# A change to a kernel

A Trainium2 kernel in raw Bass. Each change is traced through the code before it is run; then its result is given, and at the end why.

## The inputs

From the reference program:

~~~python
D_MODEL = 1024
BATCH = 1
SEQ = 1024
DEPTH = 2
N_META = 16
CHUNK = 64
META_PAD = CHUNK - N_META
D_MIX = D_MODEL
LRU_WIDTH = D_MIX // 2
LRU_HEADS = 8
LRU_HEAD_DIM = LRU_WIDTH // LRU_HEADS
LRU_C = 8.0
CONV_WIDTH = 4
CONV_LEFT = 2
CONV_RIGHT = CONV_WIDTH - 1 - CONV_LEFT
GLA_WIDTH = D_MIX - LRU_WIDTH
GLA_HEADS = 4
GLA_DV = GLA_WIDTH // GLA_HEADS
GLA_DK = GLA_DV // 2
GLA_RANK = 16
GLA_GATE_NORM = 16.0
D_FF = 4 * D_MODEL
EPS = 1e-6
IN_WIDTHS = [LRU_WIDTH, LRU_WIDTH,
             GLA_HEADS * GLA_DK, GLA_HEADS * GLA_DK,
             GLA_WIDTH, GLA_WIDTH,
             GLA_RANK, GLA_RANK]
D_IN = int(sum(IN_WIDTHS))
IN_SPLITS = [int(s) for s in np.cumsum(IN_WIDTHS)[:-1]]
kernel_name = "bidir_hymba_rglru_gla_block"
_drawn_inputs = setup_inputs
def setup_inputs(seed: int = 0) -> dict:
    key = jax.random.key(seed)
    ks = iter(jax.random.split(key, 40))
    nrm = lambda shape, scale: jax.random.normal(next(ks), shape, jnp.float32) * scale
    gain = lambda shape: 1.0 + nrm(shape, 0.05)
    def lam(shape):
        u = jax.random.uniform(next(ks), shape, jnp.float32, 0.9, 0.999)
        s = u ** (1.0 / LRU_C)
        return jnp.log(s) - jnp.log1p(-s)
    L = DEPTH
    return {
        "x": nrm((BATCH, SEQ, D_MODEL), 1.0),
        "meta_tokens": nrm((N_META, D_MODEL), 1.0),
        "norm_mix_pre": gain((L, D_MODEL)),
        "norm_mix_post": gain((L, D_MODEL)),
        "norm_mlp_pre": gain((L, D_MODEL)),
        "norm_mlp_post": gain((L, D_MODEL)),
        "w_in": nrm((L, D_MODEL, D_IN), D_MODEL ** -0.5),
        "conv_w": nrm((L, CONV_WIDTH, LRU_WIDTH), CONV_WIDTH ** -0.5),
        "conv_b": nrm((L, LRU_WIDTH), 0.01),
        "lru_wa_f": nrm((L, LRU_HEADS, LRU_HEAD_DIM, LRU_HEAD_DIM), LRU_HEAD_DIM ** -0.5),
        "lru_ba_f": nrm((L, LRU_WIDTH), 0.01),
        "lru_wx_f": nrm((L, LRU_HEADS, LRU_HEAD_DIM, LRU_HEAD_DIM), LRU_HEAD_DIM ** -0.5),
        "lru_bx_f": nrm((L, LRU_WIDTH), 0.01),
        "lru_lambda_f": lam((L, LRU_WIDTH)),
        "lru_wa_b": nrm((L, LRU_HEADS, LRU_HEAD_DIM, LRU_HEAD_DIM), LRU_HEAD_DIM ** -0.5),
        "lru_ba_b": nrm((L, LRU_WIDTH), 0.01),
        "lru_wx_b": nrm((L, LRU_HEADS, LRU_HEAD_DIM, LRU_HEAD_DIM), LRU_HEAD_DIM ** -0.5),
        "lru_bx_b": nrm((L, LRU_WIDTH), 0.01),
        "lru_lambda_b": lam((L, LRU_WIDTH)),
        "gla_wg_f": nrm((L, GLA_RANK, GLA_HEADS * GLA_DK), GLA_RANK ** -0.5),
        "gla_bg_f": nrm((L, GLA_HEADS * GLA_DK), 0.1),
        "gla_wg_b": nrm((L, GLA_RANK, GLA_HEADS * GLA_DK), GLA_RANK ** -0.5),
        "gla_bg_b": nrm((L, GLA_HEADS * GLA_DK), 0.1),
        "gla_head_norm": gain((L, GLA_WIDTH)),
        "w_out": nrm((L, D_MIX, D_MODEL), D_MIX ** -0.5),
        "w_mlp_up": nrm((L, D_MODEL, D_FF), D_MODEL ** -0.5),
        "w_mlp_down": nrm((L, D_FF, D_MODEL), D_FF ** -0.5),
    }
def setup_inputs(seed=0):
    import zlib
    import numpy as np
    out = dict(_drawn_inputs(seed))
    spreads = {}
    factors = {'lru_ba_f': 51.006,
     'lru_bx_f': 34.426,
     'lru_ba_b': 47.313,
     'lru_bx_b': 31.446,
     'gla_bg_f': 3.101,
     'gla_bg_b': 3.131}
    for name, (base, spread) in spreads.items():
        noise = np.random.default_rng([zlib.crc32(name.encode()), seed]).standard_normal(out[name].shape)
        drawn = base * np.exp(spread * noise) if base else spread * noise
        out[name] = __import__('jax').numpy.asarray(drawn.astype(out[name].dtype))
    for name, factor in factors.items():
        out[name] = (out[name] * factor).astype(out[name].dtype)
    return out
~~~

## The kernel

This version passes the check below. Parts that the changes do not touch are left out, as marked.

~~~python
import concourse.bass as bass
from concourse import mybir
from contextlib import ExitStack
from dataclasses import dataclass
L = 2
D = 1024
N_META, SEQ = 16, 1024
NT = N_META + SEQ
NB, BN = 3, 348
NP = NB * BN
KT = D // 128
LW, LT = 512, 4
# ... lines 13 to 15 left out
F_TILES, GROUPS, GT = 32, 8, 4
# ... lines 17 to 19 left out
U_OUT, U_MLP = 20, 28
UNITS = U_MLP + 8 * GROUPS
PAIRS = UNITS // 2
# ... lines 23 to 33 left out
J_O, J_MLP = 44, 52
NJ = J_MLP + 12 * GROUPS
SET_JOBS = ((NJ + 1) // 2, NJ // 2)
MIDDLE = GROUPS - 2
SKIPPED = 8 * MIDDLE
COUNTED_UNITS, COUNTED_PAIRS, COUNTED_TILES = UNITS - SKIPPED, PAIRS - SKIPPED // 2, F_TILES - GT * MIDDLE
PRODUCTS, OPERANDS, WEIGHT_SUMS = 7, 14, 8
(UP_A11, UP_S1, UP_S2, UP_S4, UP_S3, UP_A12, UP_A22,
 DN_S4, DN_S3, DN_A11, DN_S1, DN_S2, DN_A12, DN_A22) = range(OPERANDS)
W_SLOT = (0, 1, 2, 0, 1, 2, 0, 1, 2, 0, 1, 2, 0, 1)
W_RAW = (0, 2, 0, 2, 1, 3, 2, 2, 0, 2, 1, 3, 0, 2)
SUM_UP_S1, SUM_UP_S3, SUM_UP_S2, SUM_UP_S4, SUM_DN_S1, SUM_DN_S3, SUM_DN_S2, SUM_DN_S4 = range(WEIGHT_SUMS)
RAW_LOADS = (3, 2, 5, 2)
Q_A11, Q_A21, Q_A22, Q_A12 = range(4)
UP_1, UP_5, UP_6, UP_3, UP_7, UP_2, UP_4 = range(PRODUCTS)
T1, T2, T3, T4 = range(4)
T_LOADS = (3, 3, 2)
X_B22, X_T3, X_B11, X_T1, X_T2, X_B21, X_T4 = range(PRODUCTS)
# ... lines 52 to 57 left out
def j_down(g, m): return J_MLP + 12 * g + GT + m
PRE_MIX, POST_MIX, PRE_MLP, POST_MLP, NEXT_PRE_MIX = range(5)
LATE = ((2, 4), (3, KT))
BANKS = 2 * NB
NX, QT = NB * KT // 2, KT // 2
SQ_RING = 3
FIRST = 3
X_PER = LT + HEADS + 2 * NX
ROW_PARTS = ((0, 4), (6, 4), (4, 2))
# ... lines 67 to 90 left out
FULL, LAST, TAIL = Tokens(NB, BN, 0, NT), Tokens(2, 512, N_META, SEQ), Tokens(4, 256, N_META, SEQ)
# ... lines 92 to 113 left out
def units_before_last(): return U_MLP + 8
@dataclass(frozen=True)
class Halves:
# ... lines 117 to 123 left out
    def jobs(self):
# ... lines 125 to 132 left out
    def parts(self):
# ... lines 134 to 145 left out
    def place(self, n):
        return n + 1 - (n > self.frees_a) - (n > self.frees_b)
HALVES = (Halves(520, 1, (4, 6, 0, 2, 6, 0, 2, 4) + 5 * (0, 2, 4, 6), 25, 26, 0),
# ... lines 149 to 153 left out
def trunk_kernel(nc, x_in, w_units, w_zg, w_gates, w_decay, params, h_out):
# ... lines 155 to 160 left out
    with ctx:
# ... lines 162 to 183 left out
        def at(name, shape, tile, dt=f32, extra=0):
            return nc.alloc_sbuf_tensor_at(name, shape, dt, offset=base + tile * TB + extra, align_bytes=16)
        A_RS, A_ACC, A_T, A_YL, A_T3, A_SG, A_D, A_QK, A_END = 0, 1, 2, 7, 11, 12, 16, 20, 28
# ... lines 187 to 229 left out
        t_low = [at(f"t_low{i}", [128, 2, HALVES[0].width], a, f32r) for i, a in enumerate((A_ACC, A_END, A_D, A_D + 1))]
        t_high = [at(f"t_high{i}", [128, 2, HALVES[0].width], a, f32r) for i, a in enumerate((A_D + 2, A_D + 3, A_T + 3, A_T + 4))]
        Y = at("Y", [128, KT, NP], A_QK)
        act_hi = at("act_hi", [128, GT, NP], A_YL, f32r)
        act_lo = at("act_lo", [128, GT, NP], A_SG, f32r)
        assert 4 * 2 * 4 * 128 <= TB and 4 * NC * HEADS * DV <= 5 * TB and 4 * NC * 4 * DV <= 5 * TB
        wslots = (w_hl[:, 0], w_hl[:, 1], w_third, w_fourth, *w_out)
        banks = ctx.enter_context(nc.psum_tensor("banks", [128, 8, 512], f32))
# ... lines 238 to 243 stand in the diff
        def out_quarter(l, i, j, h):
            return Y[:, 4 * i + 2 * h:4 * i + 2 * h + 2, HALVES[l].cols(j)]
        def z_half(l, z, h):
            return z[h][:, :, 0:HALVES[l].width]
        def sum_part(l, sums, part):
            return sums[part % 2][:, :, 0:HALVES[l].width]
        def part_banks(l, n):
            first, t = HALVES[l].pairs[n], HALVES[l]
            return banks[:, first:first + 2, 0:t.block]
        def up_banks(l, chain):
            t, first = HALVES[l], HALVES[l].up_bank(chain, 0)
# ... lines 255 to 268 left out
        def groups_before(l, g):
            return l * MIDDLE + g - 1
# ... lines 271 to 294 left out
        mm_done = sem("mm_done")
        ps_free = [sem("ps_free_a"), sem("ps_free_b")]
# ... lines 297 to 322 left out
        act_sq, a_hi, a_lo = sem("act_sq"), sem("a_hi"), sem("a_lo")
        raw_loaded = [sem(f"raw{n}_loaded") for n in range(4)]
        t_loaded, b12_loaded = [sem(f"t_loaded{n}") for n in range(3)], sem("b12_loaded")
        x_rescaled, t_summed, t_rounded, t_split, t_stored = (sem(n) for n in ("x_rescaled", "t_summed", "t_rounded", "t_split", "t_stored"))
        up_done, t_half_used, up_copied, up_summed, relu_made = (sem(n) for n in ("up_done", "t_half_used", "up_copied", "up_summed", "relu_made"))
        wsum_made, wpart_hi, wpart_ready = sem("wsum_made"), sem("wpart_hi"), sem("wpart_ready")
        xsum_made, xpart_hi, xpart_lo = sem("xsum_made"), sem("xpart_hi"), sem("xpart_lo")
        part_done, part_added = sem("part_done"), sem("part_added")
        z_zeroed, y_spread, z_summed, y_summed = sem("z_zeroed"), sem("y_spread"), sem("z_summed"), sem("y_summed")
        waited_pool, waited_dve = sem("waited_pool"), sem("waited_dve")
        def parts_before(l, g):
            return l * MIDDLE * (HALVES[0].parts - 1) + (HALVES[l].parts - 1) * (g - 1)
        def operands_before(l, g):
            return OPERANDS * groups_before(l, g)
        def slot(h):
# ... lines 338 to 340 left out
        def done(l, j):
            return l * NJ + j + 1
        def freed(l, j):
            return l * SET_JOBS[j % 2] + j // 2 + 1
        block = ctx.enter_context(nc.Block())
        @block.sync
        def _(sp):
# ... lines 348 to 360 left out
            def raw_load(l, g, raw, quad, quarter):
                sp.dma_start(raws[raw], w_units[l, U_MLP + 8 * g + 4 * quad + quarter]).then_inc(raw_loaded[raw], 16)
# ... lines 363 to 365 left out
            def t_load_high(l, place, t, half):
                sp.dma_start(t_slot(l, place, 0).bitcast(f32), t_part(l, t, half, 0)).then_inc(t_loaded[place], 16)
            def middle_group(l, g, last):
                n = groups_before(l, g)
                def when_split(operand):
                    sp.wait_ge(wpart_ready, OPERANDS * n + operand + 1)
                sp.wait_ge(t_half_used, 4 * n + 1)
                t_load_high(l, 0, T2, 1)
                when_split(UP_S2)
                sp.wait_ge(wsum_made, WEIGHT_SUMS * n + SUM_UP_S4 + 1)
                raw_load(l, g, 0, 1, Q_A21)
                when_split(UP_S4)
                raw_load(l, g, 2, 0, Q_A22)
                when_split(UP_S3)
                raw_load(l, g, 1, 1, Q_A22)
                sp.wait_ge(t_half_used, 4 * n + 2)
                t_load_high(l, 2, T3, 1)
                when_split(UP_A12)
                raw_load(l, g, 3, 1, Q_A11)
                when_split(UP_A22)
                raw_load(l, g, 2, 1, Q_A12)
                sp.wait_ge(t_half_used, 4 * n + 3)
                t_load_high(l, 1, T4, 1)
                when_split(DN_S4)
                raw_load(l, g, 2, 1, Q_A11)
                when_split(DN_S3)
                raw_load(l, g, 0, 1, Q_A12)
                when_split(DN_A11)
                raw_load(l, g, 2, 1, Q_A22)
                if not last:
                    when_split(DN_S1)
                    raw_load(l, g + 1, 1, 0, Q_A21)
                    when_split(DN_S2)
                    raw_load(l, g + 1, 3, 0, Q_A12)
                    when_split(DN_A12)
                    raw_load(l, g + 1, 0, 0, Q_A11)
                    when_split(DN_A22)
                    raw_load(l, g + 1, 2, 0, Q_A22)
                else:
                    when_split(DN_A12)
                    pair(l, PAIRS - 4, PAIRS - 4 - 4 * MIDDLE)
            def first_quarters(l):
# ... lines 408 to 421 stand in the diff
                    for n in range(2, NX):
                        load_x(n)
                else:
                    sp.wait_ge(mm_done, FIRST + done(l - 1, J_SG[0]))
                sp.dma_start(zg_raw[:, :, :], w_zg[l]).then_inc(zgw_loaded, 16)
                sp.dma_start(gates_raw[:, :, :], w_gates[l, 0]).then_inc(gatew_loaded, 16)
                sp.dma_start(decay_w[:, :], w_decay[l].rearrange("h r n -> (h r) n")).then_inc(decayw_loaded, 16)
                pair(l, 1)
                for t in range(1, LT):
                    sp.wait_ge(gates_ready, l * LT + t)
                    sp.dma_start(gates_raw[:, :, :], w_gates[l, t]).then_inc(gatew_loaded, 16)
# ... lines 433 to 442 left out
        def _(pool):
# ... lines 444 to 459 left out
            def split(l, i, s, before, slot):
                unit = (l * COUNTED_PAIRS + i) * 2 + s
                pool.wait_ge(w_loaded[s], 16 * (l * COUNTED_PAIRS + i + 1))
                before() if callable(before) else pool.wait_ge(mm_done, FIRST + before)
                pool.sem_inc(waited_pool, 1)
                nc.gpsimd.tensor_scalar(slot[:, 0], w_raw[:, s], 1.0, 1.0, ALU.mult, ALU.mult).then_inc(w_rounded, 1)
                pool.wait_ge(w_rounded, unit + 1)
                nc.gpsimd.tensor_tensor(slot[:, 1], w_raw[:, s], slot[:, 0].bitcast(f32), ALU.subtract).then_inc(w_ready, 1)
            def split_pair(l, i, before0, before1, slots=(0, 1)):
                for s, before in ((0, before0), (1, before1)):
                    split(l, i, s, before, wslots[slots[s]])
            def downs(l, g, before0, before1):
# ... lines 472 to 515 stand in the diff
                pool.sem_inc(waited_pool, 1)
                nc.gpsimd.tensor_scalar(gates_hl[:, 0], gates_raw[:, :, :], 1.0, 1.0, ALU.mult, ALU.mult).then_inc(gates_hi, 1)
                pool.wait_ge(gates_hi, l * LT + t + 1)
                nc.gpsimd.tensor_tensor(gates_hl[:, 1], gates_raw[:, :, :], gates_hl[:, 0].bitcast(f32), ALU.subtract)\
                    .then_inc(gates_ready, 1)
            for l in range(L):
                if l > 0:
# ... lines 523 to 525 left out
                else:
                    for s in range(2):
                        pool.wait_ge(w_loaded[s], 16)
                        nc.gpsimd.tensor_scalar(wslots[s][:, 0], w_raw[:, s], 1.0, 1.0, ALU.mult, ALU.mult).then_inc(w_rounded, 1)
                pool.wait_ge(zgw_loaded, 16 * (l + 1))
                pool.sem_inc(waited_pool, 1)
                nc.gpsimd.tensor_scalar(zg_hl[:, :, 0], zg_raw[:, :, :], 1.0, 1.0, ALU.mult, ALU.mult).then_inc(zgw_step, 1)
# ... lines 533 to 553 left out
                split_pair(l, U_OUT // 2, done(l, J_SG[2]), done(l, J_SG[3]), (1, 0))
                pool.wait_ge(x_lo, l * X_PER + NX + LT)
                split_pair(l, U_OUT // 2 + 1, done(l, J_SG[3]), done(l, J_SG[3]), (4, 5))
                split_pair(l, U_OUT // 2 + 2, done(l, J_O + 1), done(l, J_O))
                split_pair(l, U_OUT // 2 + 3, done(l, J_O + 1), done(l, J_O + 1), (2, 3))
                split_pair(l, U_MLP // 2, done(l, J_O + 2), done(l, J_O + 3), (4, 5))
                split(l, U_MLP // 2 + 1, 0, done(l, J_O + 4), wslots[0])
# ... lines 561 to 574 stand in the diff
                    split(l, i0 + i, 0, done(l, j_down(g - 1, 7)), wslots[2])
                    pool.wait_ge(y_summed, 8 * (l + 1))
                    split(l, i0 + i, 1, done(l, J_O + 7), wslots[3])
                split_pair(l, i0 + 1, done(l, j_up(g, 0)), done(l, j_up(g, 1)))
                if l < L - 1:
                    by_units(2)
                    by_late_slots(3)
# ... lines 582 to 585 left out
        def _(pe):
# ... lines 587 to 596 left out
            def take_set(l, j):
                pe.wait_ge(ps_free[j % 2], FIRST + l * SET_JOBS[j % 2] + j // 2)
            def unit_job(l, unit, s, jp, jx, out=None):
                pe.wait_ge(w_ready, l * COUNTED_UNITS + unit + 3)
                pe.wait_ge(ps_free[jp % 2], FIRST + l * SET_JOBS[jp % 2] + jx)
# ... lines 602 to 604 left out
                ins.then_inc(mm_done, 1)
            def take_sum_bank(l, norm, b):
                pe.wait_ge(sum_read, sum_index(l, norm, b) + 1)
            def add_piece(l, norm, n, sbase):
                t, b, first, last = of_norm(l, norm), n // QT, n % QT == 0, n % QT == QT - 1
# ... lines 610 to 620 left out
            def first_pair(l, norm, unit, j, slots, xbase, sbase, last_sum):
# ... lines 622 to 629 left out
                for n in range(t.pieces):
# ... lines 631 to 660 left out
                    for k in (m, m + 1):
                        first = lo_pass(0, b, k)
# ... lines 663 to 673 left out
            def by_blocks(l, phase, units, slots, xs, sums):
                t, late, j0, first_block = projected_tokens(l, phase), LATE[l][phase], j_late(l, phase), total(blocks, l, phase)
                per_unit, last_k = late // len(units), len(xs) - 1
                def job(b, u, ks):
                    q = b * late + u
                    if ks[0] == 0:
                        if q in (0, NB):
                            take_set(l, j0 + q // NB)
                        before = q - BANKS
# ... lines 683 to 746 left out
            def middle_group(l, g):
# ... lines 748 to 766 left out
                def up_product(idx):
                    chain = 0 if idx in (UP_1, UP_6, UP_7, UP_4) else 1
                    slot, opens, places = W_SLOT[idx], idx in (UP_1, UP_5, UP_2), halves_of_t(idx)
                    pe.wait_ge(wpart_ready, operands + idx + 1)
                    for half in range(2):
                        if places:
                            place, load = places[half]
                            pe.wait_ge(t_loaded[place], 32 * (T_LOADS[place] * n + load))
                        for m in range(2):
                            if half == 0:
                                up_bank_free(idx, m)
                            first = t.up_bank(chain, m)
# ... lines 779 to 791 left out
                for part in range(PRODUCTS):
# ... lines 793 to 796 left out
                    for h in range(t.jobs):
                        job = t.jobs * part + h
                        before = t.job_before(job)
# ... lines 800 to 819 left out
            def to_rows(l, h, part):
# ... lines 821 to 825 left out
                first, count = ROW_PARTS[part]
# ... lines 827 to 956 left out
            for l in range(L):
# ... lines 958 to 1002 left out
                first = whole(l, 1) // 2
# ... lines 1004 to 1009 left out
        def _(act):
# ... lines 1011 to 1050 left out
            def update(l, phase, source, target):
                t, late, norm = projected_tokens(l, phase), LATE[l][phase], POST_MIX + 2 * phase
                last = t is TAIL
# ... lines 1054 to 1067 left out
                first, second = range(late // 2), range(late // 2, late)
# ... lines 1069 to 1132 left out
            for l in range(L):
# ... lines 1134 to 1236 left out
                def head_hi(h):
                    act.wait_ge(o_gated, l * HEADS + h + 1)
                    nc.scalar.activation(X[:, LT + h, 0, 0:out.n], qi[:, slot(h), out.valid()], ACT.Copy).then_inc(x_hi, 1)
# ... lines 1240 to 1271 left out
                def hidden(g, i, lows):
                    jp, c = J_MLP + i, out.all()
                    act.wait_ge(ps_free[jp % 2], FIRST + l * SET_JOBS[jp % 2] + 6 * g + jp // 2 + 1)
                    if i >= 2:
                        act.wait_ge(a_lo, FIRST + lows + i - 1)
                    else:
                        act.wait_ge(a_lo, FIRST + lows)
# ... lines 1279 to 1285 stand in the diff
                            act.dma_start(t_slot(l, place, s).bitcast(f32), t_part(l, t, half, s)).then_inc(t_loaded[place], 16)
                    def when_half_used(i):
                        act.wait_ge(t_half_used, 4 * n + i)
                    def when_multiplied(product):
                        act.wait_ge(up_done, PRODUCTS * n + product + 1)
                    def copied(product, chain, q):
                        act.wait_ge(up_done, PRODUCTS * n + product + 1)
                        nc.scalar.activation(by_up_blocks(l, quarter(l, q)), up_banks(l, chain), ACT.Copy).then_inc(up_copied, 1)
                    def square(i, q):
                        act.wait_ge(relu_made, 4 * n + i + 1)
                        nc.scalar.activation(quarter(l, q), quarter(l, q), ACT.Square).then_inc(act_sq, 1)
                    def high(part, source):
                        squares_before = {X_B22: 2, X_B11: 3, X_B21: 4}
                        sums_before = {X_T3: SUM_T3, X_T1: SUM_T1, X_T2: SUM_T2, X_T4: SUM_T4}
                        if part in squares_before:
                            act.wait_ge(act_sq, l * F_TILES + g * GT + squares_before[part])
                        else:
                            act.wait_ge(xsum_made, 4 * n + sums_before[part] + 1)
# ... lines 1304 to 1342 stand in the diff
                def scale_x(half):
                    for k in range(2):
                        m = 2 * half + k
                        ins = nc.scalar.activation(x_scaled[:, k, 0:2 * w], Y[:, m, 0:2 * w], ACT.Copy,
                                                   scale=par[:, l, P_GMLP + m:P_GMLP + m + 1])
                    ins.then_inc(x_rescaled, 1)
                def round_t(half):
                    for n, part in enumerate((T1, T2, T3, T4)):
                        act.wait_ge(t_summed, 8 * l + 4 * half + (4 if part >= T3 else (1, 3)[part]))
                        nc.scalar.activation(t_high[part][:, :, 0:w], t_made[part][:, :, 0:w], ACT.Copy).then_inc(t_rounded, 1)
# ... lines 1353 to 1359 left out
                for half in range(2):
                    for s in range(2):
                        act.dma_start(b12_part(l, half, s), t_slot(l, half, s).bitcast(f32)).then_inc(t_stored, 16)
                act.wait_ge(mm_done, FIRST + done(l, J_O + 7))
                scale_x(0)
                hidden(0, 0, l * COUNTED_TILES)
                hidden(0, 1, l * COUNTED_TILES)
                round_t(0)
                hidden(0, 2, l * COUNTED_TILES)
                store_lows(0)
                hidden(0, 3, l * COUNTED_TILES)
                act.wait_ge(t_stored, 16 * (20 * l + 12))
# ... lines 1372 to 1380 stand in the diff
                    if l < L - 1 and i == 2:
                        act.wait_ge(y_summed, 8 * (l + 1))
                        for n in range(3):
                            load_old(n, h_mid[l], out)
                if l == L - 1:
                    for n in range(2 * out.nb):
                        tiles, first = slice(n % 2 * 4, n % 2 * 4 + 4), out.first + n // 2 * out.bn
                        act.dma_start(X[:, tiles, 0, out.cols(n // 2)].bitcast(f32), h_mid[l, tiles, :, first:first + out.bn].rearrange("k p n -> p k n"))\
                            .then_inc(x_loaded[n], 16)
                act.wait_ge(a_lo, FIRST + lows_before_last(l) + GT)
# ... lines 1391 to 1395 left out
        def _(dve):
            V = nc.vector
            def scaled_out(l, jp, jx, jd, out, rows=128, factor=None):
                dve.wait_ge(mm_done, FIRST + jd)
# ... lines 1400 to 1404 left out
                ins.then_inc(ps_free[jp % 2], 1)
            def add_square(l, phase, m):
# ... lines 1407 to 1410 left out
                V.tensor_tensor(acc[:, c], acc[:, c], T[2 + m % 2][:, c], ALU.add).then_inc(acc_done, 1)
            def add_block(l, phase, b, u):
# ... lines 1413 to 1417 left out
                V.tensor_tensor(a, a, late_square(t, p), ALU.add).then_inc(acc_done, 1)
# ... lines 1419 to 1450 left out
            def update(l, phase, gain):
                t, done_before, late, add = projected_tokens(l, phase), total(pieces, l, phase), LATE[l][phase], phase == 1
                xbase = l * X_PER + NX + LT + HEADS if phase == 0 else (l + 1) * X_PER
                next_gain = (l + phase, (P_GMLP, P_GMIX)[phase])
                last = t is TAIL
# ... lines 1456 to 1478 left out
                def sums(b, us):
# ... lines 1480 to 1493 left out
                first, second = range(late // 2), range(late // 2, late)
# ... lines 1495 to 1527 left out
            lam, sp, nsp = (par[:, :, c:c + 8] for c in (P_LAM, P_SP, P_NSP))
# ... lines 1529 to 1564 left out
            for l in range(L):
# ... lines 1566 to 1777 left out
                def group(g, jd, lows, last_group=False):
                    def relu(i):
                        jp = J_MLP + i
                        dve.wait_ge(mm_done, FIRST + jd + i + 1)
                        if i >= 2:
                            dve.wait_ge(act_sq, l * F_TILES + g * GT + i - 1)
                        V.scalar_tensor_tensor(out=blk(T[i % 2], kept), in0=ps(jp, t=kept), scalar=0.0, in1=blk(rs, kept),
                                               op0=ALU.max, op1=ALU.mult).then_inc(ps_free[jp % 2], 1)
                    def hidden_lo(i):
                        dve.wait_ge(a_hi, lows + i + 1)
                        V.tensor_tensor(act_lo[:, i, kept.all()], T[2 + i % 2][:, kept.all()], act_hi[:, i, kept.all()].bitcast(f32), ALU.subtract)\
                            .then_inc(a_lo, 1)
# ... lines 1790 to 1813 left out
                def down_sum(m, jd, first):
                    jp = J_MLP + GT + m
                    dve.wait_ge(mm_done, FIRST + jd + GT + m + 1)
                    if first:
                        ins = V.tensor_copy(blk(Y[:, m, :], kept), ps(jp, t=kept))
                    else:
                        ins = V.tensor_tensor(blk(Y[:, m, :], kept), ps(jp, t=kept), blk(Y[:, m, :], kept), ALU.add)
                    ins.then_inc(ps_free[jp % 2], 1)
                def weights_sum(g, which, out, a, b, op):
                    V.tensor_tensor(raws[out], raws[a], raws[b], op).then_inc(wsum_made, 1)
                def when_summed(g, which):
# ... lines 1825 to 1839 stand in the diff
                            a, b = up_banks(l, 1), by_up_blocks(l, quarter(l, q))
                            out = b
                        else:
                            out, a, b = quarter(l, q), quarter(l, other), quarter(l, q)
                        V.tensor_tensor(out, a, b, ALU.add).then_inc(up_summed, 1)
                    def relu(i, q):
                        out = quarter(l, q)
                        dve.wait_ge(up_summed, 3 * n + i + 1)
                        V.scalar_tensor_tensor(out=out, in0=out, scalar=0.0, in1=half_rs(l, q[1]), op0=ALU.max, op1=ALU.mult)\
                            .then_inc(relu_made, 1)
                    def hidden_difference(out, a, b):
                        V.tensor_tensor(out, a, b, ALU.subtract).then_inc(xsum_made, 1)
                    def low(part, source):
                        dve.wait_ge(xpart_hi, PRODUCTS * n + part + 1)
                        V.tensor_tensor(sum_part(l, sum_lo, part), source, sum_part(l, sum_hi, part).bitcast(f32), ALU.subtract)\
                            .then_inc(xpart_lo, 1)
                    def add_part(job):
                        part, h = job // t.jobs, job % t.jobs
                        if job < t.parts - 1:
                            dve.wait_ge(part_done, parts_before(l, g) + job + 1)
                        else:
                            dve.wait_ge(mm_done, FIRST + l * NJ + J_MLP + 12 * g + 12)
# ... lines 1862 to 1867 left out
                        if job == t.frees_a:
                            ins.then_inc(ps_free[0], 6)
                        elif job == t.frees_b:
                            ins.then_inc(ps_free[1], 6)
                        else:
                            ins.then_inc(part_added, 1)
                    def add_half(first):
                        for job in range(first * t.jobs // 2, (first + 1) * t.jobs // 2):
                            add_part(job)
                    b11, b12, b21, b22 = (quarter(l, (i, j)) for i in range(2) for j in range(2))
# ... lines 1878 to 1896 stand in the diff
                    relu(0, (0, 1))
                    weights_low(g, UP_A22)
                    when_loaded(g, 3, 2)
                    when_summed(g, SUM_DN_S1)
                    weights_sum(g, SUM_DN_S3, 0, 3, 0, ALU.subtract)
                    when_summed(g, SUM_DN_S3)
# ... lines 1903 to 1919 stand in the diff
                                           op0=ALU.max, op1=ALU.mult).then_inc(relu_made, 1)
                    low(X_T3, t3[:, :, 0:t.width])
                    add_half(0)
                    dve.wait_ge(act_sq, l * F_TILES + g * GT + 3)
                    dve.wait_ge(xsum_made, 4 * n + SUM_T3 + 1)
                    hidden_difference(b12, b12, b11)
                    weights_low(g, DN_A11)
# ... lines 1927 to 1944 left out
                    dve.wait_ge(xpart_lo, PRODUCTS * n + X_B21 + 1)
# ... lines 1946 to 1957 left out
                def sum_parts(i):
# ... lines 1959 to 1963 left out
                    V.tensor_tensor(z6, z6, z1, ALU.add).then_inc(z_summed, 1)
                    V.tensor_tensor(c11, c11, z1, ALU.add).then_inc(y_summed, 1)
                    V.tensor_tensor(c12, c12, z5, ALU.add).then_inc(y_summed, 1)
                    dve.wait_ge(z_summed, added + 1)
                    V.tensor_tensor(c22, c22, z6, ALU.add).then_inc(y_summed, 1)
                    dve.wait_ge(y_summed, summed + 3)
                    V.tensor_tensor(c12, c12, z6, ALU.add).then_inc(z_summed, 1)
                    V.tensor_tensor(c21, c21, c22, ALU.add).then_inc(z_summed, 1)
                    dve.wait_ge(z_summed, added + 3)
                    V.tensor_tensor(c22, c22, z5, ALU.add).then_inc(y_summed, 1)
                w = HALVES[l].width
                first, second = slice(0, w), slice(w, 2 * w)
                def x_sums(half):
                    before = 8 * l + 4 * half
# ... lines 1978 to 1985 left out
                    if half == 1:
                        dve.wait_ge(t_stored, 16 * (20 * l + 12))
                    V.tensor_tensor(made[T1], x_scaled[:, :, second], x_scaled[:, :, first], ALU.subtract).then_inc(t_summed, 1)
                    from_x(made[T3], second, x_scaled[:, :, second], ALU.subtract)
                    dve.wait_ge(t_summed, before + 1)
                    from_x(made[T2], second, made[T1], ALU.subtract)
                    dve.wait_ge(t_summed, before + 3)
                    from_x(made[T4], first, made[T2], ALU.subtract)
                def x_low(half, part):
                    dve.wait_ge(t_rounded, 8 * l + 4 * half + part + 1)
                    dve.wait_ge(t_summed, 8 * l + 4 * half + 4)
                    V.tensor_tensor(t_low[part][:, :, 0:w], t_made[part][:, :, 0:w], t_high[part][:, :, 0:w].bitcast(f32), ALU.subtract)\
                        .then_inc(t_split, 1)
                dve.wait_ge(rs_ready, sum_index(l, PRE_MLP, kept.nb))
                group(0, l * NJ + J_MLP, l * COUNTED_TILES)
# ... lines 2001 to 2023 stand in the diff
                update(l, 1, P_GMLPPOST)
def kernel(**inputs):
    import numpy as np
    import concourse.bacc as bacc
    from concourse.bass_utils import run_bass_kernel_spmd
    a = {k: np.asarray(v) for k, v in inputs.items()}
    tokens = np.concatenate([a["meta_tokens"], a["x"][0]], axis=0)
# ... lines 2031 to 2035 left out
    w_units = np.empty((L, UNITS, 128, 8, 128), np.float32)
# ... lines 2037 to 2073 left out
        for at, name in ((P_CONVB, "conv_b"), (P_BAF, "lru_ba_f"), (P_BXF, "lru_bx_f"), (P_BAB, "lru_ba_b"),
                         (P_BXB, "lru_bx_b"), (P_LAM, "lru_lambda_f"), (P_LAM + 4, "lru_lambda_b"),
                         (P_BG, "gla_bg_f"), (P_BG + 2, "gla_bg_b"), (P_GMIX, "norm_mix_pre"),
                         (P_GMIXPOST, "norm_mix_post"), (P_GMLP, "norm_mlp_pre"), (P_GMLPPOST, "norm_mlp_post"),
                         (P_GOUT + 4, "gla_head_norm")):
# ... lines 2079 to 2089 left out
~~~

## The check

Each version is built for the chip and then run in the instruction-level simulator with its race detector on. The run must end, and the outputs must be finite and agree with the reference within bounds. A version can fail by a data race, a semaphore race, a deadlock, NaN or inf, wrong values, a read of memory that it has not written, or a refusal by the build. The simulator fills memory that was never written with NaN and refuses most reads of bytes that still belong to an earlier tile.

## Change 1, to the kernel above

~~~diff
--- before.py
+++ after.py
@@ -238,6 +238,7 @@
         def ps(j, rows=128, t=FULL):
             s = (j % 2) * NB
             return banks[0:rows, s:s + t.nb, 0:t.bn]
+        r_first = at("r_first", [128, 8, 128], A_T3)
         raws = (w_raw[:, 0], w_raw[:, 1], *(r[:, :, :] for r in r_extra))
         def quarter(l, q):
             return hid[q[0]][:, :, HALVES[l].cols(q[1])]
@@ -408,14 +409,15 @@
                 for raw, quarter in ((0, Q_A11), (1, Q_A21)):
                     sp.wait_ge(w_ready, (l * COUNTED_PAIRS + U_MLP // 2 + 4) * 2 + raw + 1)
                     raw_load(l, 1, raw, 0, quarter)
+                sp.wait_ge(a_lo, FIRST + l * COUNTED_TILES + GT)
+                sp.dma_start(r_first[:, :, :], w_units[l, U_MLP + 8 + Q_A22]).then_inc(raw_loaded[2], 16)
                 sp.wait_ge(mm_done, FIRST + done(l, j_up(0, GT - 1)))
                 sp.wait_ge(t_stored, 16 * 20 * (l + 1))
                 for place in range(2):
                     t_load(l, place, T1, place)
                 sp.wait_ge(mm_done, FIRST + done(l, j_down(0, 7)))
-                raw_load(l, 1, 2, 0, Q_A22)
+                raw_load(l, 1, 3, 0, Q_A12)
                 t_load(l, 2, T2, 0)
-                raw_load(l, 1, 3, 0, Q_A12)
             for l in range(L):
                 pair(l, 0)
                 if l == 0:
@@ -472,44 +474,6 @@
                 i0 = U_MLP // 2 + 4 * g
                 split_pair(l, i0 + 2, before0, before1)
                 split_pair(l, i0 + 3, done(l, j_down(g, 1)), done(l, j_down(g, 3)))
-            def rounded(l, g, operand, before):
-                raw, n = W_RAW[operand], groups_before(l, g)
-                sums = {UP_S1: SUM_UP_S1, UP_S2: SUM_UP_S2, UP_S3: SUM_UP_S3, UP_S4: SUM_UP_S4,
-                        DN_S1: SUM_DN_S1, DN_S2: SUM_DN_S2, DN_S3: SUM_DN_S3, DN_S4: SUM_DN_S4}
-                loads = {UP_A11: 1, UP_A12: 1, UP_A22: 2, DN_A11: 4, DN_A12: 3, DN_A22: 5}
-                if operand in sums:
-                    pool.wait_ge(wsum_made, WEIGHT_SUMS * n + sums[operand] + 1)
-                else:
-                    pool.wait_ge(raw_loaded[raw], 16 * (RAW_LOADS[raw] * n + loads[operand]))
-                before()
-                pool.sem_inc(waited_pool, 1)
-                nc.gpsimd.tensor_scalar(wslots[W_SLOT[operand]][:, 0], raws[raw], 1.0, 1.0, ALU.mult, ALU.mult).then_inc(wpart_hi, 1)
-            def middle_group(l, g, last):
-                def products(n):
-                    return lambda: pool.wait_ge(part_done, parts_before(l, g) + HALVES[l].jobs * n)
-                def ups(n):
-                    return lambda: pool.wait_ge(up_done, PRODUCTS * groups_before(l, g) + n)
-                def before_group():
-                    pool.wait_ge(mm_done, FIRST + done(l, j_down(g - 1, 7)))
-                rounded(l, g, UP_S1, before_group)
-                rounded(l, g, UP_S2, before_group)
-                rounded(l, g, UP_S4, ups(1))
-                rounded(l, g, UP_S3, ups(2))
-                rounded(l, g, UP_A12, ups(3))
-                rounded(l, g, UP_A22, ups(4))
-                rounded(l, g, DN_S4, ups(5))
-                rounded(l, g, DN_S3, ups(6))
-                rounded(l, g, DN_A11, ups(7))
-                rounded(l, g, DN_S1, products(1))
-                rounded(l, g, DN_S2, products(2))
-                rounded(l, g, DN_A12, products(3))
-                rounded(l, g, DN_A22, products(4))
-                if last:
-                    split_pair(l, units_before_last() // 2, products(6), group_done(l, g))
-                else:
-                    rounded(l, g + 1, UP_A11, products(6))
-            def group_done(l, g):
-                return lambda: pool.wait_ge(mm_done, FIRST + done(l, j_down(g, 7)))
             def split_gates(l, t):
                 pool.wait_ge(gatew_loaded, 16 * (l * LT + t + 1))
                 pool.wait_ge(mm_done, FIRST + (done(l, j_lru(t - 1, 3)) if t > 0 else l * NJ))
@@ -561,14 +525,12 @@
                 pool.wait_ge(x_lo, l * X_PER + NX + LT + HEADS + behind_mixer(l).pieces)
                 split(l, U_MLP // 2 + 1, 1, done(l, J_O + 5), wslots[1])
                 downs(l, 0, done(l, j_up(0, 2)), done(l, j_up(0, 3)))
-                rounded(l, 1, UP_A11, lambda: pool.wait_ge(mm_done, FIRST + done(l, j_down(0, 5))))
                 pool.wait_ge(t_stored, 16 * 20 * (l + 1))
                 for z in (*Z1, *Z5, *Z6):
                     nc.gpsimd.memset(z[:, :, :], 0.0).then_inc(z_zeroed, 1)
-                with pool.Fori(1, MIDDLE) as g:
-                    middle_group(l, g, False)
-                middle_group(l, MIDDLE, True)
                 g, i0 = GROUPS - 1, units_before_last() // 2
+                split(l, i0, 0, lambda: pool.wait_ge(part_done, parts_before(l, MIDDLE) + HALVES[l].jobs * 6), wslots[0])
+                split(l, i0, 1, done(l, j_down(MIDDLE, 7)), wslots[1])
                 def by_units(i):
                     split_pair(l, i0 + i, done(l, j_up(g, 2)), done(l, j_up(g, 3)))
                 def by_late_slots(i):
@@ -1279,7 +1241,17 @@
                     nc.scalar.activation(T[2 + i % 2][:, c], T[i % 2][:, c], ACT.Square).then_inc(act_sq, 1)
                     act.wait_ge(act_sq, l * F_TILES + g * GT + i + 1)
                     nc.scalar.activation(act_hi[:, i, c], T[2 + i % 2][:, c], ACT.Copy).then_inc(a_hi, 1)
-                def middle_group(g, last):
+                def rounded(g, operand, first=False):
+                    raw, n = W_RAW[operand], groups_before(l, g)
+                    sums = {UP_S1: SUM_UP_S1, UP_S2: SUM_UP_S2, UP_S3: SUM_UP_S3, UP_S4: SUM_UP_S4,
+                            DN_S1: SUM_DN_S1, DN_S2: SUM_DN_S2, DN_S3: SUM_DN_S3, DN_S4: SUM_DN_S4}
+                    loads = {UP_A11: 1, UP_A12: 1, UP_A22: 2, DN_A11: 4, DN_A12: 3, DN_A22: 5}
+                    if operand in sums:
+                        act.wait_ge(wsum_made, WEIGHT_SUMS * n + sums[operand] + 1)
+                    else:
+                        act.wait_ge(raw_loaded[raw], 16 * (RAW_LOADS[raw] * n + loads[operand]))
+                    nc.scalar.activation(wslots[W_SLOT[operand]][:, 0], r_first[:, :, :] if first else raws[raw], ACT.Copy).then_inc(wpart_hi, 1)
+                def middle_group(g, first, last):
                     n = groups_before(l, g)
                     def t_load(place, t, half, parts=(0, 1)):
                         for s in parts:
@@ -1304,39 +1276,60 @@
                         if part >= 2:
                             act.wait_ge(part_done, parts_before(l, g) + HALVES[l].jobs * (part - 1))
                         nc.scalar.activation(sum_part(l, sum_hi, part), source, ACT.Copy).then_inc(xpart_hi, 1)
+                    def when_added(parts):
+                        act.wait_ge(part_done, parts_before(l, g) + HALVES[l].jobs * parts)
+                    act.wait_ge(mm_done, FIRST + done(l, j_down(g - 1, 7)))
+                    rounded(g, UP_S1, first)
+                    if first:
+                        act.wait_ge(t_stored, 16 * 20 * (l + 1))
+                    rounded(g, UP_S2)
                     copied(UP_1, 0, (0, 0))
+                    rounded(g, UP_S4)
                     when_half_used(1)
                     t_load(0, T2, 1, (1,))
                     copied(UP_5, 1, (1, 0))
+                    rounded(g, UP_S3)
                     t_load(1, T3, 0)
                     when_half_used(2)
                     t_load(2, T3, 1, (1,))
                     copied(UP_6, 0, (0, 1))
+                    rounded(g, UP_A12)
+                    when_multiplied(UP_3)
+                    rounded(g, UP_A22)
                     t_load(0, T4, 0)
                     square(0, (0, 1))
                     when_half_used(3)
                     t_load(1, T4, 1, (1,))
                     copied(UP_7, 0, (1, 1))
+                    square(1, (1, 1))
+                    rounded(g, DN_S4)
+                    high(X_B22, quarter(l, (1, 1)))
                     if not last:
                         t_load(2, T2, 0)
-                    square(1, (1, 1))
-                    high(X_B22, quarter(l, (1, 1)))
+                    when_multiplied(UP_2)
+                    rounded(g, DN_S3)
+                    square(2, (0, 0))
                     high(X_T3, t3[:, :, 0:HALVES[l].width])
-                    square(2, (0, 0))
-                    square(3, (1, 0))
                     when_half_used(4)
                     when_multiplied(UP_4)
-                    for place in range(2):
+                    rounded(g, DN_A11)
+                    square(3, (1, 0))
+                    for place, (part, source, operand) in enumerate(((X_B11, (0, 0), DN_S1), (X_T1, (0, 1), DN_S2))):
+                        high(part, quarter(l, source))
+                        rounded(g, operand)
                         if not last:
                             t_load(place, T1, place)
                             continue
                         for s in range(2):
                             act.dma_start(t_slot(l, place, s).bitcast(f32), b12_part(l, place, s)).then_inc(b12_loaded, 16)
-                    high(X_B11, quarter(l, (0, 0)))
-                    high(X_T1, quarter(l, (0, 1)))
                     high(X_T2, quarter(l, (1, 1)))
+                    rounded(g, DN_A12)
                     high(X_B21, quarter(l, (1, 0)))
+                    rounded(g, DN_A22)
                     high(X_T4, quarter(l, (1, 0)))
+                    if not last:
+                        when_added(6)
+                        rounded(g + 1, UP_A11)
                 w = HALVES[l].width
                 def store_t(part, half, s):
                     act.dma_start(t_part(l, part, half, s), (t_high, t_low)[s][part][:, :, 0:w].bitcast(f32)).then_inc(t_stored, 16)
@@ -1372,9 +1365,12 @@
                 scale_x(1)
                 round_t(1)
                 store_lows(1)
-                with act.Fori(1, MIDDLE) as g:
-                    middle_group(g, False)
-                middle_group(MIDDLE, True)
+                act.wait_ge(mm_done, FIRST + done(l, j_down(0, 5)))
+                rounded(1, UP_A11)
+                middle_group(1, True, False)
+                with act.Fori(2, MIDDLE) as g:
+                    middle_group(g, False, False)
+                middle_group(MIDDLE, False, True)
                 act.wait_ge(h_stored, 16 * (2 * NX * l + out.pieces))
                 for i in range(GT):
                     hidden(GROUPS - 1, i, lows_before_last(l))
@@ -1825,15 +1821,16 @@
                     dve.wait_ge(wsum_made, WEIGHT_SUMS * groups_before(l, g) + which + 1)
                 def when_loaded(g, raw, load):
                     dve.wait_ge(raw_loaded[raw], 16 * (RAW_LOADS[raw] * groups_before(l, g) + load))
-                def weights_low(g, operand):
+                def weights_low(g, operand, first=False):
                     slot = wslots[W_SLOT[operand]]
                     dve.wait_ge(wpart_hi, operands_before(l, g) + operand + 1)
-                    V.tensor_tensor(slot[:, 1], raws[W_RAW[operand]], slot[:, 0].bitcast(f32), ALU.subtract).then_inc(wpart_ready, 1)
-                def first_up_sum(g):
+                    V.tensor_tensor(slot[:, 1], r_first[:, :, :] if first else raws[W_RAW[operand]], slot[:, 0].bitcast(f32), ALU.subtract).then_inc(wpart_ready, 1)
+                def first_up_sum(g, first=False):
                     when_loaded(g, 1, 1)
                     when_loaded(g, 2, 1)
-                    weights_sum(g, SUM_UP_S1, 2, 1, 2, ALU.add)
-                def middle_group(g, last):
+                    a22 = r_first[:, :, :] if first else raws[2]
+                    V.tensor_tensor(a22, raws[1], a22, ALU.add).then_inc(wsum_made, 1)
+                def middle_group(g, first, last):
                     t, n = HALVES[l], groups_before(l, g)
                     def up_sum(i, q, other):
                         if other is None:
@@ -1878,19 +1875,21 @@
                     when_summed(g, SUM_UP_S1)
                     weights_sum(g, SUM_UP_S3, 1, 0, 1, ALU.subtract)
                     when_summed(g, SUM_UP_S3)
-                    weights_sum(g, SUM_UP_S2, 0, 2, 0, ALU.subtract)
-                    weights_low(g, UP_S1)
+                    V.tensor_tensor(raws[0], r_first[:, :, :] if first else raws[2], raws[0], ALU.subtract).then_inc(wsum_made, 1)
+                    weights_low(g, UP_S1, first)
                     when_loaded(g, 3, 1)
                     when_summed(g, SUM_UP_S2)
                     dve.wait_ge(wpart_ready, operands_before(l, g) + UP_S1 + 1)
                     weights_sum(g, SUM_UP_S4, 2, 3, 0, ALU.subtract)
                     weights_low(g, UP_S2)
+                    if first:
+                        spread()
                     weights_low(g, UP_S4)
                     weights_low(g, UP_S3)
+                    weights_low(g, UP_A12)
                     when_loaded(g, 0, 2)
                     when_loaded(g, 1, 2)
                     weights_sum(g, SUM_DN_S1, 1, 0, 1, ALU.add)
-                    weights_low(g, UP_A12)
                     dve.wait_ge(up_done, PRODUCTS * n + UP_3 + 1)
                     dve.wait_ge(up_copied, 4 * n + 3)
                     up_sum(0, (0, 1), None)
@@ -1903,17 +1902,17 @@
                     weights_sum(g, SUM_DN_S2, 3, 1, 3, ALU.subtract)
                     dve.wait_ge(up_copied, 4 * n + 4)
                     up_sum(1, (1, 1), (1, 0))
+                    relu(1, (1, 1))
                     when_loaded(g, 2, 3)
                     when_summed(g, SUM_DN_S2)
                     weights_sum(g, SUM_DN_S4, 2, 2, 3, ALU.subtract)
-                    relu(1, (1, 1))
+                    dve.wait_ge(up_done, PRODUCTS * n + UP_2 + 1)
+                    up_sum(2, (0, 0), None)
                     weights_low(g, DN_S4)
+                    relu(2, (0, 0))
+                    low(X_B22, b22)
                     dve.wait_ge(act_sq, l * F_TILES + g * GT + 2)
                     hidden_difference(t3[:, :, 0:t.width], b22, b12)
-                    dve.wait_ge(up_done, PRODUCTS * n + UP_2 + 1)
-                    up_sum(2, (0, 0), None)
-                    low(X_B22, b22)
-                    relu(2, (0, 0))
                     weights_low(g, DN_S3)
                     dve.wait_ge(up_done, PRODUCTS * n + UP_4 + 1)
                     V.scalar_tensor_tensor(out=by_up_blocks(l, b21), in0=up_banks(l, 0), scalar=0.0, in1=by_up_blocks(l, half_rs(l, 0)),
@@ -2001,23 +2000,25 @@
                 dve.wait_ge(h_stored, 16 * (2 * NX * l + kept.pieces))
                 for m in range(KT):
                     if m == KT - 1:
+                        first_up_sum(1, True)
                         weights_low(1, UP_A11)
                     down_sum(m, l * NJ + J_MLP, True)
-                    if m == 0:
+                    if m == 1:
                         x_sums(1)
-                    if 1 <= m < 3:
-                        x_low(1, 2 * m - 2)
-                        x_low(1, 2 * m - 1)
-                for j in (j_down(0, 6), j_down(0, 7)):
-                    dve.wait_ge(ps_free[j % 2], FIRST + freed(l, j))
-                for h in range(2):
-                    V.tensor_tensor(out_quarter(l, 1, 0, h), out_quarter(l, 1, 0, h), out_quarter(l, 1, 1, h), ALU.subtract).then_inc(y_spread, 1)
-                first_up_sum(1)
-                dve.wait_ge(z_zeroed, 6 * (l + 1))
-                dve.wait_ge(y_spread, 2 * (l + 1))
-                with dve.Fori(1, MIDDLE) as g:
-                    middle_group(g, False)
-                middle_group(MIDDLE, True)
+                    if 2 <= m < 4:
+                        x_low(1, 2 * m - 4)
+                        x_low(1, 2 * m - 3)
+                def spread():
+                    for j in (j_down(0, 6), j_down(0, 7)):
+                        dve.wait_ge(ps_free[j % 2], FIRST + freed(l, j))
+                    for h in range(2):
+                        V.tensor_tensor(out_quarter(l, 1, 0, h), out_quarter(l, 1, 0, h), out_quarter(l, 1, 1, h), ALU.subtract).then_inc(y_spread, 1)
+                    dve.wait_ge(z_zeroed, 6 * (l + 1))
+                    dve.wait_ge(y_spread, 2 * (l + 1))
+                middle_group(1, True, False)
+                with dve.Fori(2, MIDDLE) as g:
+                    middle_group(g, False, False)
+                middle_group(MIDDLE, False, True)
                 dve.wait_ge(part_added, HALVES[l].added_before + HALVES[l].added * GROUPS - HALVES[l].added)
                 group(GROUPS - 1, l * NJ + j_up(GROUPS - 1, 0), lows_before_last(l), l == L - 1)
                 projected(l, 1, j_down(GROUPS - 1, 0), True)
~~~

### Trace

1. Hunks in order.
 - Allocation: new `r_first`, `[128, 8, 128]` f32, at tile `A_T3` (11).
 - SP `first_quarters`: quarter A22 of group 1 goes to `r_first` on `raw_loaded[2]`, after a wait on `a_lo`. The raw 3 load moves ahead of `t_load(l, 2, T2, 0)`.
 - Pool: `rounded`, `middle_group` and the Fori are removed; two `split` calls remain for `i0`.
 - ACT: gains `rounded` (writes `wslots[..][:, 0]`, increments `wpart_hi`), interleaved with copies, squares and `high`; group 1 is peeled.
 - DVE: `weights_low` and `first_up_sum` get a `first` form; some steps are reordered; `x_sums(1)` and `x_low(1, ..)` run one m later; `spread()` moves into group 1; group 1 is peeled.

2. `r_first` bytes. It takes 8*128*4 = 4096 per partition. `act_hi` covers tiles 7 to 10 and `act_lo` 12 to 15, so both miss tile 11. The printed `t_low` and `t_high` tiles are 1, 28, 16, 17, 18, 19, 5 and 6. The places of `x_scaled`, `t_made` and `T` are left out, so an alias there cannot be settled from the printed lines. Group use of the tile is `sum_hi[1]`, written by ACT's `high` for the odd parts. Its first write in group 1 is ACT's `high(X_T3, ...)`, which waits for the `xsum_made` of DVE's `hidden_difference(t3...)`.

3. Do all reads of `r_first` precede that write? ACT reads it in `rounded(g, UP_S1, first)`. DVE waits `wpart_hi` for UP_S1 in `weights_low(g, UP_S1, first)` before going on. The other readers, S1 sum, S2 sum and low part, are earlier on DVE. The strict FIFO of ACT and DVE does not make a DVE read-after-write safe, as the Trainium skill's VectorE page warns; here `when_summed(g, SUM_UP_S1)` and `when_summed(g, SUM_UP_S3)` stand between the S1 write and the S2 read. In layer 1 the DMA is behind `a_lo` of group 0, long after layer 0's last `sum_hi` read.

4. Counts on `raw_loaded[2]` for n=0. Load 1 is `r_first` (16). Loads 2 to 4 follow splits of UP_S4, UP_A22 and DN_S4; load 5 follows DN_A11; the next A22 follows DN_A22. `RAW_LOADS[2]` = 5 matches. Load 2 waits for S4's split, which is behind `when_loaded(g, 2, 1)`, so no two loads on that semaphore overlap. Raw 3 has A12, then A11: 2 per group.

5. `raws[2]` in group 1 is now first written by `weights_sum(g, SUM_UP_S4, 2, 3, 0...)`: A12 - S2, both operands other buffers. Did the old DMA wait on `j_down(0, 7)` protect these bytes? DVE waits `when_loaded(g, 3, 1)`, and SP issues that load only after `mm_done` for `j_down(0, 7)` and all `t_stored`. The protection is inherited. S3 = A11 - A21 and S2 = S1 - A11 keep their values.

6. DVE at m=7 now runs `first_up_sum(1, True)` before `down_sum(7)`. Raw 1 needs the pool split behind `j_down(0, 3)`; DVE has done sums 0 to 6, so PE is past that. `r_first` needs `a_lo` of group 0, already given. `weights_low(1, UP_A11)` needs ACT's `rounded(1, UP_A11)`, behind `j_down(0, 5)`, again reachable. ACT reaches it after `store_lows(1)`, which needs the lows issued by DVE at m=2 and 3. No cycle.

7. The shift of `x_sums(1)` to m=1: `down_sum(1)` writes `Y[:, 1]`, while `scale_x(1)` reads tiles 2 and 3 (`m = 2 * half + k`). `down_sum(2)` follows on the same queue, and ACT's read of Y ended before `x_rescaled`. The body of `from_x` is left out.

8. Waits that left with Pool. UP_S1 and UP_S2 had `before_group` plus, in order, the `t_stored` wait. ACT has the `mm_done` wait before UP_S1, and `t_stored` 16*20*(l+1) before UP_S2's slot 2. Slot 1 is `w_hl[:, 1]`. The z memsets lose the wait for `j_down(0, 5)` but keep `t_stored` and the split behind `j_down(0, 3)`. Between those points PE still reads slot 0 and the act tiles; the act tiles were still read by jobs 6 and 7 in the old order too. Z addresses are left out.

9. Slot reuse, operand k over k-3, on ACT.
 - UP_S4 after `copied(UP_1)`; UP_S3 after `copied(UP_5)`; UP_A12 after `copied(UP_6)`.
 - UP_A22 after `when_multiplied(UP_3)`; DN_S4 after `copied(UP_7)`; DN_S3 after UP_2; DN_A11 after UP_4.
 - DN_S1 follows `high(X_B11)`, part 2, which waits one product; DN_S2 follows part 3, two products; DN_A12 part 4, three; DN_A22 part 5, four. Next UP_A11 has `when_added(6)`.
 Each equals the old `ups` or `products` number.

10. Cycle between ACT and DVE inside a group?
 - `square(0)` needs relu 0, behind `weights_low(g, UP_A12)`, whose rounding ACT issued earlier; `up_copied` 3 is also earlier.
 - `square(1)` needs relu 1, now ahead of the DN_S4 sum; it needs `up_copied` 4, from `copied(UP_7)`.
 - `rounded(g, DN_S4)` needs load 3 of raw 2, behind UP_A22's low, issued before relu 1.
 - UP_2 needs no DN operand, so up sum 2 comes through; `weights_low(g, DN_S4)` and relu 2 follow. `low(X_B22)` needs `high(X_B22)`, already on ACT before `square(2)`.
 - `high(X_T3)` needs the T3 difference, behind `act_sq` 2. DVE then needs DN_S3, earlier on ACT; UP_4; then DN_A11, given before `square(3)`.
 The DVE tail is left out, yet ACT supplies `high` parts in the old order, each weight by its old threshold.

11. `spread()` sits between the lows of S2 and S4. It waits on DVE's own `ps_free`, its own `y_spread`, and pool memsets, which need only `t_stored`. It precedes `add_half(0)`, the first printed use of the Y quarters. Peeled trips: 1, then 2 to 5, then 6, matching PE and SP groups 1 to 6.

12. Raw overwrites: `weights_low(g, UP_A12)` reads `raws[3]` before its second load, since SP waits `when_split(UP_A12)`. The DN_S1 sum moved later, still on load 2 of raws 0 and 1. Pool's final splits: slot 0's last operand is DN_A12, product index 5, thus six products; slot 1's is DN_A22, thus `j_down(MIDDLE, 7)`. `wpart_hi` now has ACT alone as incrementer.

13. Legality: the ACT Copy from f32 SBUF into a weight slot is the form used for `x_hi`; ScalarE may read and write SBUF. The rounded remainder is taken by DVE from the same source.

14. No printed line gives a failure. The riskiest access is the early DMA into tile 11; its wait on `a_lo`, and the `wpart_hi` and `xsum_made` waits before `high(X_T3, ...)`, close the visible hazards, with the unseen addresses of `x_scaled` and Z as the remaining doubt. The forecast is that the version passes.

Verdict before the run: it passes the check (chance of passing: 77 in 100).

### Result

The version passed the check. It also gave the right result on a Trainium2 chip.

## Why change 1 passed

A near version failed with a data race:

~~~text
RaceCondition: Single-core race (core 0)
WRITE(w_third_85) without proper synchronization with prior op READ(t_high0_120) that updates t_stored to 208, but this WRITE only waited on t_stored >= 192. The prior op is SDMA packets on HWDGE queue of Activation (qActDynamicHW) engines 0,1,2,3,4,5,6,7,8,9,10,11,12,13,14,15 (#38 on engine 0).
Prior Instruction I-11136 : ACT DMACopy wait:S[t_rounded]>=5 out=[dt.float32@t_mem_set+266240:[[1040, 128], [1, 1040]]] in=[dt.float32@t_high0_120_set:[[1040, 128], [1, 1040]]] queue=qActDynamicHW mode=Copy oob_is_err=True cce_op=AluOpType.bypass single_packet=False ant_dge_precooked=True  update:S[t_stored]+=16
[cut]
~~~

From that version to this one:

~~~diff
--- before.py
+++ after.py
@@ -1281,4 +1281,6 @@
                     act.wait_ge(mm_done, FIRST + done(l, j_down(g - 1, 7)))
                     rounded(g, UP_S1, first)
+                    if first:
+                        act.wait_ge(t_stored, 16 * 20 * (l + 1))
                     rounded(g, UP_S2)
                     copied(UP_1, 0, (0, 0))
~~~

The easiest break is the first rounding of `UP_S2`, which moved from Pool to ACT. `W_SLOT` gives `UP_S2` slot 2, which is `w_third`, and the near version's message shows that this write meets the bytes of `t_high0`. ACT's DMA store may still be reading those bytes.

The old Pool code ran `pool.wait_ge(t_stored, 16 * 20 * (l + 1))` before `middle_group`, so every store had ended. ACT's own last wait was `16 * (20 * l + 12)`, or 192 for l = 0. The message's store waits `t_rounded` >= 5 (half 1, first part) and raises `t_stored` to 208, the thirteenth of 20 stores.

No other wait orders them. `rounded` waits for `SUM_UP_S2`, which needs only `r_first` and raws 0 and 1. SP issues those loads before its own `t_stored` wait. The `mm_done` wait for `j_down(g - 1, 7)` says nothing of the half 1 stores. Issuing the stores earlier on ACT's queue does not complete them: the Trainium skill's DMA page makes only the completion semaphore the ordering.

The two added lines wait for 320 in layer 0 and 640 in layer 1 before the write. Only group 1 needs them, as no further `t_stored` increment is printed within a layer. The rule comes from the message and that page. The address of `w_third` is left out.

The trace in hindsight. The forecast was right. Step 8 decided it, with "`t_stored` 16*20*(l+1) before UP_S2's slot 2". It did not say that slot 2 shares bytes with `t_high0`, nor why no other wait would do, and step 14 called the DMA into tile 11 the riskiest access instead.

Step 11 is false in "pool memsets, which need only `t_stored`": in Pool's order they also follow `downs`, whose last split waits for `j_down(0, 3)`, as step 8 itself says. The conclusion stands.

Steps 2, 7, 8 and 10 left open the places of `x_scaled`, `t_made` and Z, the body of `from_x` and the DVE tail. The passing run shows no fault from them in the simulator; the chip run shows a right result.

To carry over. When work moves from one engine to another, list every wait the old engine had already passed in its order, including those standing before the moved block. Check that the new engine waits for DMA reads of aliased bytes by their full semaphore count, even when it issued those DMAs itself.
